# A change to a kernel

A Trainium2 kernel in raw Bass. Each change is traced through the code before it is run; then its result is given, and at the end why.

## The inputs

From the reference program:

~~~python
D_MODEL = 1024
BATCH = 1
SEQ = 1024
DEPTH = 2
DEC_BATCH = 8
DEC_SEQ = 4
PAST_LEN = 8192
PAGE_SIZE = 128
N_MIXERS = 2
BRANCH = D_MODEL
HEAD_DIM = 128
N_HEADS = BRANCH // HEAD_DIM
HEAD_DK = HEAD_DIM
HEAD_DV = HEAD_DIM
CONV_W = 3
HGRN_CHUNK = 64
N_CONV_LAYERS = (DEPTH + 1) // 2
N_HGRN_LAYERS = DEPTH // 2
RMS_EPS = 1e-6
LOG_F_FLOOR = -20.0
kernel_name = "hybrid_shortconv_hgrn2_decode_step"
_drawn_inputs = setup_inputs
def setup_inputs(seed: int = 0) -> dict:
    key = jax.random.key(seed)
    ks = jax.random.split(key, 11)
    E = BRANCH
    return {
        "x_prompt": jax.random.normal(ks[0], (BATCH, SEQ, D_MODEL), jnp.float32),
        "x_sample": jax.random.normal(ks[1], (DEC_BATCH, DEC_SEQ, D_MODEL), jnp.float32),
        "state_conv": jax.random.normal(ks[2], (N_CONV_LAYERS, DEC_BATCH, CONV_W - 1, E), jnp.float32),
        "state_hgrn": 0.5 * jax.random.normal(ks[3], (N_HGRN_LAYERS, DEC_BATCH, N_HEADS, HEAD_DK, HEAD_DV), jnp.float32),
        "norm_pre": 1.0 + 0.05 * jax.random.normal(ks[4], (DEPTH, D_MODEL), jnp.float32),
        "w_in": jax.random.normal(ks[5], (DEPTH, D_MODEL, 4 * E), jnp.float32) * D_MODEL ** -0.5,
        "conv_w": jax.random.normal(ks[6], (N_CONV_LAYERS, CONV_W, E), jnp.float32) * CONV_W ** -0.5,
        "hgrn_lb_logits": 0.5 * jax.random.normal(ks[7], (N_HGRN_LAYERS, E), jnp.float32),
        "hgrn_onorm": 1.0 + 0.05 * jax.random.normal(ks[8], (N_HGRN_LAYERS, HEAD_DV), jnp.float32),
        "w_out": jax.random.normal(ks[9], (DEPTH, E, D_MODEL), jnp.float32) * E ** -0.5,
        "norm_post": 1.0 + 0.05 * jax.random.normal(ks[10], (DEPTH, D_MODEL), jnp.float32),
    }
def setup_inputs(seed=0):
    import zlib
    import numpy as np
    out = dict(_drawn_inputs(seed))
    spreads = {}
    factors = {}
    for name, (base, spread) in spreads.items():
        noise = np.random.default_rng([zlib.crc32(name.encode()), seed]).standard_normal(out[name].shape)
        drawn = base * np.exp(spread * noise) if base else spread * noise
        out[name] = __import__('jax').numpy.asarray(drawn.astype(out[name].dtype))
    for name, factor in factors.items():
        out[name] = (out[name] * factor).astype(out[name].dtype)
    return out
~~~

## The kernel

This version passes the check below. Parts that the changes do not touch are left out, as marked.

~~~python
from contextlib import ExitStack
import concourse.bass as bass
from concourse import mybir
F32 = mybir.dt.float32
F32R = mybir.dt.float32r
U8 = mybir.dt.uint8
ALU = mybir.AluOpType
ACT = mybir.ActivationFunctionType
AX = mybir.AxisListType
P = 128
D = 1024
KT = D // P
NP = 1024
NB, NS = 8, 4
NSAMP = NB * NS
T = NP + NSAMP
CH = T // 3
NCH = 3
CK = NP // P
# ... lines 20 to 25 left out
TT = CK + 1
# ... lines 27 to 29 left out
class Events:
    def __init__(self, sem, names):
        self.sem, self.names = sem, list(names)
        self.index = {n: k for k, n in enumerate(self.names)}
        self.cursor = 0
    def now(self, name):
        assert self.names[self.cursor % len(self.names)] == name, (name, self.names[self.cursor % len(self.names)])
        self.cursor += 1
        return self.sem
    def at(self, round_, name):
        return round_ * len(self.names) + self.index[name] + 1
def build(nc, x_prompt, x_sample, state_conv, state_hgrn, norm_pre, w_in, conv_w, lb_logits, onorm,
          w_out, norm_post, y_prompt, y_sample, conv_p, conv_s, hgrn_p, hgrn_s):
    ctx = ExitStack()
    with ctx:
        def sb(name, shape, dt=F32):
            return ctx.enter_context(nc.sbuf_tensor(name, shape, dt))
        def sem(name):
            return ctx.enter_context(nc.semaphore(name))
# ... lines 49 to 59 left out
            return [reg[:, at + i * D:at + (i + 1) * D] for i in range(2)]
        ident = sb("ident", [P, P])
        cst = sb("cst", [P, 65])
        PRE, POST, CW, LBL, ONRM = 0, 2 * KT, 4 * KT, 7 * KT, 8 * KT
        lb = sb("lb", [P, 2, KT])
        eps = sb("eps", [P, 1])
        masks = {m: sb(f"mask{m}", [P, P // 2], U8) for m in MASKED}
        mask4 = sb("mask_within4", [P, P])
# ... lines 68 to 73 stand in the diff
                self.at = at
            def take(self, n):
                self.at += n
                assert self.at <= ARENA, self.at
                return arena[:, self.at - n:self.at]
        pl = Plan()
        st_x = [pl.take(D) for _ in range(3)]
        st_n = [pl.take(D) for _ in range(2)]
# ... lines 82 to 86 left out
        c_st = pl.take(KT * 2 * NB)
# ... lines 88 to 92 left out
        UL = 2 + NP
        c_u = pl.take(UL + NB * (NS + 2))
# ... lines 95 to 97 left out
        c_w = pl.take(3)
        pl = Plan()
        r_am = pl.take(CK * P)
        r_kt = pl.take((CK + 1) * P)
        r_K = pl.take(T)
        r_Q, r_f, r_q, r_kr, r_vr, r_g = [pl.take(T) for _ in range(6)]
        r_vt = pl.take((CK + 1) * P)
        r_s = pl.take(CK * P)
# ... lines 106 to 112 stand in the diff
        r_sq = r_Q
        def rows_at(at):
            return arena[:, at:at + D]
        o_x = [rows_at(i * D) for i in range(3)]
        o_n = [rows_at((3 + i) * D) for i in range(2)]
        o_t = rows_at(5 * D + 224 + T)
        o_g = rows_at(8 * T + 64)
        o_tr = [rows_at(8 * T + 64 + (1 + i) * D) for i in range(2)]
        assert 8 * T + 64 + 3 * D <= ARENA
        def o_part(i, half):
            rows = (wraw[:, 0].rearrange("p k c -> p (k c)"), wraw[:, 1].rearrange("p k c -> p (k c)"), r_q, r_vr)[i]
            return rows[:, half * HALF:(half + 1) * HALF]
        bank = [ctx.enter_context(nc.psum_tensor(f"bank{i}", [P, 512], F32)) for i in range(8)]
        x1_dram = nc.dram_tensor("x1_scratch", (T, D), F32, kind="Internal").ap()
        x_in = [sem(f"x_in{i}") for i in range(3)]
        vec_in, cst_in = sem("vec_in"), sem("cst_in")
        w_in_s = [sem(f"w_loaded{i}") for i in range(2)]
        w_hi, w_lo = sem("w_hi"), sem("w_lo")
# ... lines 131 to 137 stand in the diff
        S_DT = Events(sem("start_dve_split"), ["ta", "tb"])
        S_LO = Events(sem("start_dve_lo"), ["lo"])
        S_PE = Events(sem("start_pe"), ["ta", "tb"])
        eps_set = sem("eps_set")
        K_PE, K_DVE, K_ACT = sem("const_pe"), sem("const_dve"), sem("const_act")
        C_ACT = Events(sem("conv_act"), ["g0", "g1", "g2", "h0", "h1", "h2"])
        C_DVE = Events(sem("conv_dve"), ["st", "cw", "a0", "a1", "a2", "last", "o0", "o1", "o2", "l0", "l1", "l2"])
        tail_pe, tail_act = sem("state_pe"), sem("state_act")
        y_done, w_used, part_done, part_moved = sem("y_done"), sem("w_out_used"), sem("part_done"), sem("part_moved")
        A_PO = Events(sem("out_act"), ["s0", "s1", "sd1", "sq", "sd2"])
        V_PO = Events(sem("out_dve"), ["ms", "rs", "t0", "t1", "x1", "rs2", "xn"])
        P_TR = Events(sem("turn_pe"), ["ta", "tb"])
        V_TR = Events(sem("turn_dve"), ["ga", "gb", "lo"])
        A_TR = Events(sem("turn_act"), ["hi"])
        A_P2 = Events(sem("out2_act"), ["s0", "s1", "sd1"])
        V_P2 = Events(sem("out2_dve"), ["ms", "rs", "t0", "t1", "x"])
        V_Y = Events(sem("out2_sum"), ["y0", "y1"])
# ... lines 155 to 165 stand in the diff
        g_in = sem("norm_post_in")
        xr_in = [sem(f"residual_in{i}") for i in range(3)]
        stored = [sem(f"rows_stored{i}") for i in range(3)]
        cout = sem("conv_out")
        NW1, NW2, NW3 = 4 * KT, 5 * KT, 9 * KT
        G_IN2, G_OUT2 = 3 * NW1, 6 * NW1
        def wsrc(w, col):
# ... lines 173 to 179 left out
        def rows_of(i):
            return P if i < CK else NSAMP
# ... lines 182 to 184 left out
        def _(sp):
# ... lines 186 to 197 left out
            sp.dma_start(st_row[0:2 * NB, :], state_conv[0].rearrange("b w c -> (b w) c")).then_inc(cst_in, 16)
# ... lines 199 to 214 left out
            def x_rows(i, out):
                p, s = (y_prompt, y_sample) if out else (x_prompt, x_sample)
                return p[0, i * P:(i + 1) * P, :] if i < CK else s.rearrange("b s d -> (b s) d")
# ... lines 218 to 231 left out
            sp.dma_start(o_g, norm_post[0:1, :].broadcast_to([P, D])).then_inc(g_in, 16)
# ... lines 233 to 261 left out
            sp.dma_start(o_g, norm_post[1:2, :].broadcast_to([P, D])).then_inc(g_in, 16)
# ... lines 263 to 274 left out
        def _(pool):
            pool.memset(ident[:, :], 0.0).then_inc(pool_ev.now("id0"), 1)
            pool.wait_ge(pool_ev.sem, pool_ev.at(0, "id0"))
            pool.affine_select(out=ident[:, :], in_=ident[:, :], compare_op=ALU.not_equal, fill=1.0, base=0,
                               pattern=[[-1, P]], channel_multiplier=1).then_inc(pool_ev.now("id"), 1)
            for i, m in enumerate(MASKED):
                scr = st_ms[:, 64 * i:64 * i + 64]
                v = scr.rearrange("p (b r) -> p b r", r=m)
                nb = 64 // m
                pool.memset(scr, 1.0).then_inc(pool_ev.now(f"m{m}a"), 1)
                pool.wait_ge(pool_ev.sem, pool_ev.at(0, f"m{m}a"))
                pool.affine_select(out=v, in_=v, compare_op=ALU.is_ge, fill=0.0, base=0,
                                   pattern=[[-2 * m, nb], [0, m]], channel_multiplier=1).then_inc(pool_ev.now(f"m{m}b"), 1)
# ... lines 288 to 300 stand in the diff
            pool.affine_select(out=v, in_=v, compare_op=ALU.is_ge, fill=0.0, base=0,
                               pattern=[[-B4, P // B4], [0, B4]], channel_multiplier=1).then_inc(pool_ev.now("d1"), 1)
            pool.wait_ge(pool_ev.sem, pool_ev.at(0, "d1"))
            pool.affine_select(out=v, in_=v, compare_op=ALU.is_ge, fill=0.0, base=0,
                               pattern=[[B4, P // B4], [1, B4]], channel_multiplier=-1).then_inc(pool_ev.now("d2"), 1)
# ... lines 306 to 314 stand in the diff
                spread_v(h)
        @block.tensor
        def _(pe):
            pe.wait_ge(pool_ev.sem, pool_ev.at(0, "id"))
            pe.wait_ge(vec_in, 5 * 16)
            nc.tensor.transpose(bank[7][:, 0:65], st_vec[0:65, :], ident[0:65, 0:65]).then_inc(K_PE, 1)
            pe.wait_ge(cst_in, 16)
            for k in range(KT):
                mm = nc.tensor.transpose(bank[6][:, k * 16:(k + 1) * 16], st_row[0:16, k * P:(k + 1) * P],
                                         ident[0:16, 0:16])
                if k < NCH:
                    mm.then_inc(bank_free[k], 1)
            mm.then_inc(K_PE, 1)
            pe.wait_ge(K_DVE, 2)
            pairs = ((3, 4), (5, 6))
            def turn_input(i):
# ... lines 331 to 334 left out
                for half in range(2):
                    for k in range(4):
                        kk = half * 4 + k
                        mm = nc.tensor.transpose(bank[pairs[i % 2][half]][:, k * P:k * P + r],
                                                 st_n[i % 2][0:r, kk * P:(kk + 1) * P], ident[0:r, 0:r])
                    mm.then_inc(S_PE.now("ta" if half == 0 else "tb"), 1)
            def group(b, w, src, c, use, mid=None):
                pe.wait_ge(bank_free[b], emptied(use))
                for k in range(KT):
# ... lines 344 to 346 left out
                    for i, (wi, hi) in enumerate(((0, 0), (1, 0), (0, 1))):
                        mm = nc.tensor.matmul(bank[b][:, 0:CH], w[wi][:, k, :], rhs[hi],
                                              start=(k == 0 and i == 0), stop=(k == KT - 1 and i == 2))
                mm.then_inc(proj_done, 1)
# ... lines 351 to 373 left out
            for half in range(2):
                for k in range(4):
                    kk = half * 4 + k
                    mm = nc.tensor.transpose(bank[6 + half][0:18, k * P:(k + 1) * P],
                                             c_last[:, kk * 18:(kk + 1) * 18], ident[:, :])
                mm.then_inc(tail_pe, 1)
            def products(k, halves_, w, src, i, start, stop):
                r = rows_of(i)
                for side, terms in ((0, (0, 1)), (1, (0,))):
                    for b, half in halves_:
                        for wi in terms:
                            mm = nc.tensor.matmul(bank[b][0:r, :], src[side][:, k, i * P:i * P + r],
                                                  w[wi][:, half * HALF:(half + 1) * HALF],
                                                  start=(start and side == 0 and wi == 0), stop=(stop and side == 1))
                return mm
            def turn_rows(i):
# ... lines 390 to 393 left out
                for half, name in enumerate(("ta", "tb")):
                    for k in range(4):
                        kk = half * 4 + k
                        mm = nc.tensor.transpose(bank[6 + half][:, k * P:k * P + r],
                                                 o_n[i % 2][0:r, kk * P:(kk + 1) * P], ident[0:r, 0:r])
                    mm.then_inc(P_TR.now(name), 1)
# ... lines 400 to 409 left out
            for i in range(3):
                for k in (KT - 2, KT - 1):
                    mm = products(k, ((2 * i, 0), (2 * i + 1, 1)), wout_tile(reg_a, k), o0, i, False, k == KT - 1)
                mm.then_inc(y_done, 1)
            TURN = {(3, 3): 0, (4, 3): 1, (4, 7): 2, (5, 7): 3, (6, 3): 4, (6, 7): 5, (7, 7): 6}
            for i in range(3, TT):
                pe.wait_ge(V_PO.sem, V_PO.at(i - 3, "t1"))
                for k in range(KT):
                    b = 2 * (i % 3)
                    mm = products(k, ((b, 0), (b + 1, 1)), wout_tile(reg_a, k), o0, i, k == 0, k == KT - 1)
                    if k == KT - 1:
                        mm.then_inc(y_done, 1)
                    elif i == TT - 1 and k < 2:
                        mm.then_inc(w_used, 1)
# ... lines 424 to 426 left out
            def tokens(c, n=P):
                return slice(c * P, c * P + n)
            def level(h, m):
                b = bank[3 + LEVELS.index(m) % 2]
                if m >= 32:
                    for i in range(NP // (2 * m)):
                        at = 2 * i * m
                        mm = nc.tensor.matmul(b[0:m, i * m:(i + 1) * m], r_K[:, at:at + m], r_Q[:, at + m:at + 2 * m],
                                              start=True, stop=True)
                else:
                    for c in range(CK):
                        rhs = r_Q[:, tokens(c)].rearrange("p (b two r) -> p b two r", two=2, r=m)[:, :, 1, :]
                        mm = nc.tensor.matmul(b[:, c * 64:(c + 1) * 64].rearrange("p (b r) -> p b r", r=m),
                                              r_K[:, tokens(c)], rhs, start=True, stop=True)
                mm.then_inc(PR.now(f"L{m}"), 1)
            def turn_output(h):
                pe.wait_ge(VR.sem, VR.at(h, "ons"))
                for c in range(CK):
                    nc.tensor.transpose(bank[5 + c // 4][:, tokens(c % 4)], r_kt[:, tokens(c)], ident[:, :])
                nc.tensor.transpose(bank[7][:, 256:256 + NSAMP], r_kt[0:NSAMP, CK * P:],
                                    ident[0:NSAMP, 0:NSAMP]).then_inc(ot_done, 1)
            def rec(h, s, last):
                if s == 0:
                    if last is not None:
                        turn_output(last)
                elif s == 1:
                    for c in range(NCH):
# ... lines 454 to 462 stand in the diff
                        nc.tensor.matmul(bank[3 + c // 4][:, tokens(c % 4)], r_K[:, tokens(c)], r_Q[:, tokens(c)],
                                         start=True, stop=True)
                    nc.tensor.matmul(bank[7][0:NSAMP, 0:NSAMP], r_K[:, NP:], r_Q[:, NP:], start=True,
                                     stop=True).then_inc(PR.now("dg"), 1)
# ... lines 467 to 475 stand in the diff
                    nc.tensor.matmul(bank[7][0:NSAMP, 0:P], r_as[0:NSAMP, :], r_vt[0:NSAMP, CK * P:],
                                     start=True, stop=False)
                    for b in range(NB):
                        mm = nc.tensor.matmul(bank[7][0:NSAMP, 0:P], r_qb[:, b * NSAMP:(b + 1) * NSAMP], r_s[:, tokens(b)],
                                              start=False, stop=(b == NB - 1))
                    mm.then_inc(PR.now("os"), 1)
# ... lines 482 to 492 stand in the diff
                    level(h, 32)
                elif s == 7:
                    pe.wait_ge(VR.sem, VR.at(h, "w32"))
                    level(h, 64)
                elif s == 8:
                    pe.wait_ge(VR.sem, VR.at(h, "w64"))
                    for c in range(CK):
                        mm = nc.tensor.transpose(bank[5 + c // 4][:, tokens(c % 4)], r_K[:, tokens(c)], ident[:, :])
                    mm.then_inc(PR.now("kt"), 1)
                elif s == 9:
                    pe.wait_ge(AR.sem, AR.at(h, "kt"))
                    for c in range(CK):
                        mm = nc.tensor.matmul(bank[5 + c // 4][:, tokens(c % 4)], r_kt[:, tokens(c)], r_vt[:, tokens(c)],
                                              start=True, stop=True)
                    mm.then_inc(PR.now("u"), 1)
                elif s == 10:
                    pe.wait_ge(VR.sem, VR.at(h, f"s{CK - 1}"))
                    for c in range(CK):
                        dst = bank[3 + c // 4][:, tokens(c % 4)]
                        mm = nc.tensor.matmul(dst, r_am[:, tokens(c)], r_vt[:, tokens(c)], start=True, stop=(c == 0))
                        if c:
                            mm = nc.tensor.matmul(dst, r_Q[:, tokens(c)], r_s[:, tokens(c - 1)], start=False, stop=True)
                        if c % 4 == 3:
                            mm.then_inc(PR.now(f"o{c // 4}"), 1)
# ... lines 517 to 528 left out
            def iteration(j, last):
                base = NW2 - 1 + 4 * j
                for t in range(4):
                    runs = list(tile(base + t, (1 + t) % 2, bank_use(base + t)))
# ... lines 533 to 538 left out
            def part(n, ks):
# ... lines 540 to 544 left out
                for k in ks:
                    mm = products(k, ((n % 3, n % 2),), wout_tile(reg_b, k), o1, n // 2, k == 0, k == KT - 2)
                if ks[-1] == KT - 2:
                    mm.then_inc(part_done, 1)
# ... lines 549 to 588 left out
        def _(act):
            A = nc.scalar.activation
            def split_hi(s, half, used, dst=None):
                act.wait_ge(w_in_s[s], half * 16)
                act.wait_ge(proj_done, used)
                A(wsplit[:, s, 0] if dst is None else dst, wraw[:, s], ACT.Copy).then_inc(w_hi, 1)
            def normalise(i):
                r = P if i < 8 else NSAMP
# ... lines 597 to 599 left out
                A(st_scr[0:r, :], st_x[i % 3][0:r, :], ACT.Square,
                  accum_out=small[0:r, i:i + 1]).then_inc(S_AN.now("sq"), 1)
                act.wait_ge(S_AN.sem, S_AN.at(i, "sq"))
                A(small[0:r, 16 + i:17 + i], small[0:r, i:i + 1], ACT.Sqrt, bias=eps[0:r, :],
                  scale=1.0 / D).then_inc(S_AN.now("sd"), 1)
            def move_v(c):
                act.wait_ge(proj_done, 2 * c + 1)
                A(c_v[:, c * CH:(c + 1) * CH], bank[c][:, 0:CH], ACT.Copy).then_inc(bank_free[c], 1)
# ... lines 608 to 610 left out
            for i in range(9):
                r = P if i < 8 else NSAMP
# ... lines 613 to 617 left out
                A(halves(reg_a)[0][:, :, i * P:i * P + r], st_t[i % 2].rearrange("p (k t) -> p k t", k=KT)[:, :, 0:r],
                  ACT.Copy).then_inc(S_AT.now("hi"), 1)
# ... lines 620 to 622 left out
            A(st_lb[:, 1], st_lb[:, 0], ACT.Exp).then_inc(K_ACT, 1)
            move_v(2)
            act.wait_ge(S_LO.sem, S_LO.at(8, "lo"))
            def conv_tiles(j, first=False):
                for t in range(1 if first else 0, 4):
                    n3 = 12 * j + 3 * t
                    split_hi((t + 1) % 2, j * 2 + ((t + 1) // 2 + 1), n3 + 1)
                    if t == 0:
                        for c in range(NCH):
                            act.wait_ge(proj_done, n3 + (c + 1))
                            A(c_v[:, c * CH:(c + 1) * CH], bank[c][:, 0:CH], ACT.Copy).then_inc(bank_free[c], 1)
                    if t == 3:
                        for c in range(NCH):
                            act.wait_ge(proj_done, n3 + (c + 1))
                            A(c_g[:, c * CH:(c + 1) * CH], bank[c][:, 0:CH], ACT.Sigmoid).then_inc(C_ACT.now(f"g{c}"), 1)
                        for c in range(NCH):
                            act.wait_ge(C_DVE.sem, C_DVE.at(j, f"o{c}"))
                            A(reg_b[:, bass.ds(j * T + c * CH, CH)], c_o[:, c * CH:(c + 1) * CH],
                              ACT.Copy).then_inc(C_ACT.now(f"h{c}"), 1)
# ... lines 642 to 644 left out
            for half in range(2):
                act.wait_ge(tail_pe, 2)
                A(c_last18[0:18, half * 512:(half + 1) * 512], bank[6 + half][0:18, :], ACT.Copy).then_inc(tail_act, 1)
            def square(src, dst, ev, name, col, r):
                A(dst[0:r, :], src, ACT.Square, accum_out=small[0:r, col:col + 1]).then_inc(ev.now(name), 1)
            def col(n, what):
                return 8 * (n % 2) + ("a", "b", "ms", "sd", "rs", "ms2", "sd2", "rs2").index(what)
            def root(n, src, dst, r, scale=1.0 / D):
                return A(small[0:r, col(n, dst):col(n, dst) + 1], small[0:r, col(n, src):col(n, src) + 1], ACT.Sqrt,
# ... lines 654 to 662 left out
            def turned_hi(i):
                r = rows_of(i)
                act.wait_ge(V_TR.sem, V_TR.at(i, "gb"))
                A(halves(reg_b)[0][:, :, i * P:i * P + r], o_tr[i % 2].rearrange("p (k t) -> p k t", k=KT)[:, :, 0:r],
                  ACT.Copy).then_inc(A_TR.now("hi"), 1)
            def evac(kind, c, done, h):
                act.wait_ge(proj_done, done)
                src = bank[c][:, 0:CH]
                cols = slice(c * CH, (c + 1) * CH)
                if kind == "q":
                    if h is not None and c == 0:
                        act.wait_ge(VR.sem, VR.at(h, "qc"))
                    A(r_q[:, cols], src, ACT.Sigmoid).then_inc(q_sig, 1)
                elif kind == "z":
                    A(r_g[:, cols], src, ACT.Sigmoid).then_inc(z_sig, 1)
                elif kind == "v":
                    A(r_vr[:, cols], src, ACT.Copy).then_inc(bank_free[c], 1)
                else:
                    A(r_f[:, cols], src, ACT.Sigmoid)
                    A(r_kr[:, cols], src, ACT.Sigmoid, scale=-1.0).then_inc(bank_free[c], 1)
# ... lines 683 to 688 left out
            for i in range(TT):
                r = rows_of(i)
                act.wait_ge(V_PO.sem, V_PO.at(i, "ms"))
                root(i, "ms", "sd", r).then_inc(A_PO.now("sd1"), 1)
# ... lines 693 to 707 left out
            def turn_hi(h):
                act.wait_ge(o_rdy, h + 1)
                A(reg_a[:, bass.ds(h * T, T)], r_o, ACT.Copy).then_inc(o_hi, 1)
            states = r_s.rearrange("p (b v) -> p b v", b=NB)
            def rec(h, s, last):
                if s == 1:
                    if last is None:
                        act.wait_ge(V_TR.sem, V_TR.at(TT - 1, "lo"))
                    else:
# ... lines 717 to 722 stand in the diff
                    if last is not None:
# ... lines 724 to 730 stand in the diff
                    act.wait_ge(AR.sem, AR.at(h, "os"))
                    A(bank[7][0:NSAMP, P:2 * P], r_os[0:NSAMP, :], ACT.Square,
                      accum_out=small[0:NSAMP, CK:CK + 1]).then_inc(AR.now("sqs"), 1)
                elif s == 7:
                    act.wait_ge(VR.sem, VR.at(h, "snew"))
                    act.dma_start(hgrn_s[0, :, bass.ds(h, 1)].rearrange("b h k v -> k (b h) v"), states).then_inc(s0_out, 16)
                elif s == 8:
                    act.wait_ge(PR.sem, PR.at(h, "kt"))
                    for half in range(2):
                        ins = A(r_kt[:, half * 512:(half + 1) * 512], bank[5 + half][:, :], ACT.Copy)
                    ins.then_inc(AR.now("kt"), 1)
                elif s == 10:
                    act.wait_ge(PR.sem, PR.at(h, "o1"))
                    for half in range(2):
                        A(r_sq[:, half * 512:(half + 1) * 512], bank[3 + half][:, :], ACT.Square).then_inc(AR.now(f"sq{half}"), 1)
                    act.wait_ge(VR.sem, VR.at(h, "r1"))
                    A(small[:, 16:16 + CK], small[:, 0:CK], ACT.Sqrt, bias=eps[:, :], scale=1.0 / P).then_inc(AR.now("sd"), 1)
                    A(small[0:NSAMP, 16 + CK:17 + CK], small[0:NSAMP, CK:CK + 1], ACT.Sqrt, bias=eps[0:NSAMP, :],
                      scale=1.0 / P).then_inc(AR.now("sds"), 1)
                    act.wait_ge(VR.sem, VR.at(h, f"s{CK - 1}"))
                    act.dma_start(hgrn_p[0, 0, bass.ds(h, 1)].rearrange("h k v -> k (h v)"),
                                  r_s[:, (CK - 1) * P:]).then_inc(sp_out, 16)
# ... lines 753 to 773 left out
            def move_parts(first, last):
                for n in range(first, last):
                    act.wait_ge(part_done, n + 1)
                    A(o_part(n // 2, n % 2), bank[n % 3][:, :], ACT.Copy).then_inc(part_moved, 1)
# ... lines 778 to 807 left out
            for n in range(TT):
# ... lines 809 to 811 left out
                root(n, "ms", "sd", r).then_inc(A_P2.now("sd1"), 1)
        @block.vector
        def _(dve):
            V = nc.vector
            def split_lo(count, s, dst=None, hi=None):
                dve.wait_ge(w_hi, count)
                d, h = (wsplit[:, s, 1], wsplit[:, s, 0]) if dst is None else (dst, hi)
                V.tensor_tensor(d, wraw[:, s], h.bitcast(F32), ALU.subtract).then_inc(w_lo, 1)
# ... lines 820 to 825 left out
            V.tensor_tensor(st_lb[:, 0], cst[:, LBL:LBL + KT], cst[:, LBL:LBL + KT], ALU.subtract).then_inc(K_DVE, 1)
            def normalise(i):
                r = P if i < 8 else NSAMP
                dve.wait_ge(S_AN.sem, S_AN.at(i, "sd"))
# ... lines 830 to 836 left out
            def start_lo(i):
                r = P if i < 8 else NSAMP
                dve.wait_ge(S_AT.sem, S_AT.at(i, "hi"))
                V.tensor_tensor(h_lo[:, :, i * P:i * P + r], st_t[i % 2].rearrange("p (k t) -> p k t", k=KT)[:, :, 0:r],
                                h_hi[:, :, i * P:i * P + r].bitcast(F32), ALU.subtract).then_inc(S_LO.now("lo"), 1)
            normalise(0)
            for i in range(9):
                r = P if i < 8 else NSAMP
# ... lines 845 to 849 left out
                for half, name in enumerate(("ta", "tb")):
                    dve.wait_ge(S_PE.sem, S_PE.at(i, name))
                    src = bank[((3, 4), (5, 6))[i % 2][half]][:, :].rearrange("p (k t) -> p k t", k=4)[:, :, 0:r]
                    g = cst[:, PRE + 4 * half:PRE + 4 * half + 4].unsqueeze(2).broadcast_to([P, 4, r])
# ... lines 854 to 864 left out
            V.tensor_tensor(lb[:, 0], st_lb[:, 3], st_lb[:, 3], ALU.subtract).then_inc(K_DVE, 1)
            dve.wait_ge(K_DVE, 6)
            V.tensor_scalar(lb[:, 1], lb[:, 0], -1.0, 1.0, ALU.mult, ALU.add).then_inc(K_DVE, 1)
            dve.wait_ge(pool_ev.sem, pool_ev.at(0, "qb0"))
# ... lines 869 to 871 left out
            us = c_u[:, UL:].rearrange("p (b s) -> p b s", b=NB)
            accs = c_acc[:, NP:].rearrange("p (b s) -> p b s", b=NB)
            def conv_tiles(j, first=False):
                for t in range(4):
# ... lines 876 to 878 left out
                    if t == 0:
                        V.tensor_copy(us[:, :, 0:2], c_st[:, bass.ds(j * 2 * NB, 2 * NB)]
                                      .rearrange("p (b w) -> p b w", b=NB)).then_inc(C_DVE.now("st"), 1)
# ... lines 882 to 884 left out
                    if t == 1:
                        for c in range(NCH):
                            dve.wait_ge(proj_done, 2 * c + 2 if first else n3 + (c + 1))
                            dve.wait_ge(bank_free[c], emptied(4 * j + 1))
                            a, b = c * CH, min((c + 1) * CH, NP)
                            ins = V.tensor_tensor(c_u[:, 2 + a:2 + b], bank[c][:, 0:b - a], c_v[:, a:b], ALU.mult)
                            if c == NCH - 1:
                                ins = V.tensor_tensor(us[:, :, 2:], bank[c][:, b - a:CH].rearrange("p (b s) -> p b s", b=NB),
                                                      c_v[:, b:].rearrange("p (b s) -> p b s", b=NB), ALU.mult)
# ... lines 894 to 897 left out
                        V.tensor_scalar(c_acc[:, 0:NP], c_u[:, 0:NP], c_w[:, 0:1], None, ALU.mult)
                        V.tensor_scalar(accs, us[:, :, 0:NS], c_w[:, 0:1], None, ALU.mult).then_inc(C_DVE.now("a0"), 1)
                        for w in (1, 2):
                            dve.wait_ge(C_DVE.sem, C_DVE.at(j, f"a{w - 1}"))
                            V.scalar_tensor_tensor(c_acc[:, 0:NP], c_u[:, w:w + NP], c_w[:, w:w + 1], c_acc[:, 0:NP],
                                                   ALU.mult, ALU.add)
                            V.scalar_tensor_tensor(accs, us[:, :, w:w + NS], c_w[:, w:w + 1], accs, ALU.mult,
                                                   ALU.add).then_inc(C_DVE.now(f"a{w}"), 1)
                        V.tensor_copy(c_last[:, bass.ds(j * 18, 2)], c_u[:, NP:NP + 2])
                        V.tensor_copy(c_last[:, bass.ds(j * 18 + 2, 16)].rearrange("p (b w) -> p b w", b=NB),
                                      us[:, :, NS:]).then_inc(C_DVE.now("last"), 1)
                    if t == 2:
                        dve.wait_ge(C_DVE.sem, C_DVE.at(j, "a2"))
                        for c in range(NCH):
                            dve.wait_ge(proj_done, n3 + (c + 1))
                            cols = slice(c * CH, (c + 1) * CH)
                            V.tensor_tensor(c_acc[:, cols], bank[c][:, 0:CH], c_acc[:, cols], ALU.mult).then_inc(bank_free[c], 1)
                    if t == 3:
                        for c in range(NCH):
                            dve.wait_ge(C_ACT.sem, C_ACT.at(j, f"g{c}"))
                            cols = slice(c * CH, (c + 1) * CH)
# ... lines 919 to 921 left out
                        for c in range(NCH):
                            dve.wait_ge(C_ACT.sem, C_ACT.at(j, f"h{c}"))
                            V.tensor_tensor(reg_b[:, bass.ds(KT * T + c * CH + j * T, CH)], c_o[:, c * CH:(c + 1) * CH],
                                            reg_b[:, bass.ds(j * T + c * CH, CH)].bitcast(F32),
                                            ALU.subtract).then_inc(C_DVE.now(f"l{c}"), 1)
# ... lines 927 to 929 left out
            def col(n, what, r):
                at = 8 * (n % 2) + ("a", "b", "ms", "sd", "rs", "ms2", "sd2", "rs2").index(what)
                return small[0:r, at:at + 1]
            def scaled_y(n, r, V_ev, A_ev, sources, x_ready):
# ... lines 934 to 936 left out
                V.reciprocal(col(n, "rs", r), col(n, "sd", r)).then_inc(V_ev.now("rs"), 1)
                dve.wait_ge(V_ev.sem, V_ev.at(n, "rs"))
                for half in range(2):
                    part = slice(half * HALF, (half + 1) * HALF)
# ... lines 941 to 945 left out
            def turned(i):
# ... lines 947 to 951 left out
                for half, (name, g_name) in enumerate((("ta", "ga"), ("tb", "gb"))):
# ... lines 953 to 955 left out
                    g = cst[:, first:first + 4].unsqueeze(2).broadcast_to([P, 4, r])
                    V.tensor_tensor(dst[:, 4 * half:4 * half + 4, 0:r], src, g, ALU.mult).then_inc(V_TR.now(g_name), 1)
            def turned_lo(i):
# ... lines 959 to 961 left out
                V.tensor_tensor(hl[:, :, i * P:i * P + r], o_tr[i % 2].rearrange("p (k t) -> p k t", k=KT)[:, :, 0:r],
                                hh[:, :, i * P:i * P + r].bitcast(F32), ALU.subtract).then_inc(V_TR.now("lo"), 1)
# ... lines 964 to 991 left out
            def level(h, m):
                dve.wait_ge(VR.sem, VR.at(h, f"u{m // 2}"))
                dve.wait_ge(PR.sem, PR.at(h, f"L{m}"))
                nb = NP // (2 * m)
                kl, _ = pairs(r_K[:, 0:NP], m)
                _, qr = pairs(r_Q[:, 0:NP], m)
                tt = r_tt[:, 0:NP // 2].rearrange("p (b two r) -> p b two r", two=2, r=m // 2)[:, :, :, 0]
                tl, tr = tt[:, :, 0], tt[:, :, 1]
                V.tensor_tensor(qr, qr, tl.unsqueeze(2).broadcast_to([P, nb, m]), ALU.mult)
                V.tensor_tensor(kl, kl, tr.unsqueeze(2).broadcast_to([P, nb, m]), ALU.mult).then_inc(VR.now(f"w{m}"), 1)
                b = bank[3 + LEVELS.index(m) % 2]
                if m >= 32:
                    for i in range(64 // m):
                        rows, cols = slice(2 * i * m, (2 * i + 1) * m), slice((2 * i + 1) * m, (2 * i + 2) * m)
                        dst = r_am[rows, :].rearrange("p (c t) -> p c t", c=CK)[:, :, cols]
                        ins = V.tensor_copy(dst, b[0:m, :].rearrange("p (c t) -> p c t", c=CK)[:, :, i * m:(i + 1) * m])
                else:
                    dst = r_am.rearrange("p (c b two r) -> p c b two r", c=CK, two=2, r=m)[:, :, :, 1, :]
                    shape = [P, CK, 64 // m, m]
                    mask = masks[m][:, :].rearrange("p (b r) -> p b r", r=m)
                    ins = V.copy_predicated(dst, mask.unsqueeze(1).broadcast_to(shape),
                                            b[:, :].rearrange("p (c b r) -> p c b r", c=CK, r=m))
                ins.then_inc(VR.now(f"c{m}"), 1)
                dve.wait_ge(VR.sem, VR.at(h, f"w{m}"))
                V.tensor_tensor(tl, tl, tr, ALU.mult).then_inc(VR.now(f"u{m}"), 1)
            def every(ap, n, i):
                return ap.rearrange("p (b n) -> p b n", n=n)[:, :, i]
            def prepare(h):
# ... lines 1020 to 1025 stand in the diff
                V.tensor_scalar(r_f, r_f, lbh[:, 1:2], lbh[:, 0:1], ALU.mult, ALU.add).then_inc(VR.now("fa"), 1)
                dve.wait_ge(VR.sem, VR.at(h, "fa"))
                V.tensor_scalar(r_f, r_f, F_FLOOR, None, ALU.max).then_inc(VR.now("f"), 1)
                dve.wait_ge(VR.sem, VR.at(h, "f"))
                V.tensor_tensor(r_tt[:, :], every(r_f, 2, 0), every(r_f, 2, 1), ALU.mult).then_inc(VR.now("tt"), 1)
            def gate(h):
                dve.wait_ge(ot_done, h + 1)
                for a, b, src in ((0, 512, bank[5][:, :]), (512, NP, bank[6][:, :]), (NP, T, bank[7][:, 256:256 + NSAMP])):
                    ins = V.scalar_tensor_tensor(r_o[:, a:b], src, cst[:, ONRM:ONRM + 1], r_g[:, a:b], ALU.mult, ALU.mult)
                ins.then_inc(o_rdy, 1)
            def turn_lo(h):
                dve.wait_ge(o_hi, h + 1)
                V.tensor_tensor(reg_a[:, bass.ds(h * T + KT * T, T)], r_o, reg_a[:, bass.ds(h * T, T)].bitcast(F32),
                                ALU.subtract).then_inc(o_lo, 1)
            def rec(h, s, last):
                inv_f = r_am[:, 0:T // 2].rearrange("p (b two) -> p b two", two=2)
                inv_t = r_am[:, T // 2:3 * T // 4]
                if s == 0:
                    if last is not None:
                        gate(last)
                    dve.wait_ge(VR.sem, VR.at(h, "tt"))
                    V.reciprocal(inv_f, r_f.rearrange("p (b n) -> p b n", n=B4)[:, :, 1:3]).then_inc(VR.now("rf"), 1)
                    V.reciprocal(inv_t, every(r_tt[:, :], 2, 1)).then_inc(VR.now("rt"), 1)
                elif s == 1:
                    dve.wait_ge(VR.sem, VR.at(h, "rt"))
                    for ap, i, factor, name in ((r_Q, 0, inv_f[:, :, 0], "q0"), (r_Q, 2, every(r_f, B4, 2), "q2"),
                                                (r_Q, 3, every(r_tt[:, :], 2, 1), "q3"),
                                                (r_K, 0, every(r_f, B4, 1), "k0"), (r_K, 2, inv_f[:, :, 1], "k2"),
# ... lines 1054 to 1059 stand in the diff
                elif s == 3:
                    dve.wait_ge(PR.sem, PR.at(h, "dg"))
                    dve.wait_ge(VR.sem, VR.at(h, "k3"))
                    for half in range(2):
                        ins = V.tensor_tensor(r_am[:, half * 512:(half + 1) * 512].rearrange("p (c t) -> p c t", c=4),
                                              bank[3 + half][:, :].rearrange("p (c t) -> p c t", c=4),
                                              mask4[:, :].unsqueeze(1).broadcast_to([P, 4, P]), ALU.mult)
                    ins.then_inc(VR.now("am"), 1)
                    V.tensor_tensor(r_as[:, :], bank[7][0:NSAMP, 0:NSAMP], mask4[0:NSAMP, 0:NSAMP],
                                    ALU.mult).then_inc(VR.now("as"), 1)
                    four = [ap.rearrange("p (b n) -> p b n", n=B4) for ap in (r_Q, r_K)]
                    for i, ap in enumerate(four):
                        ins = V.tensor_tensor(ap, ap, every(r_tt[:, :], 2, i).unsqueeze(2).broadcast_to([P, T // B4, B4]),
                                              ALU.mult)
                    ins.then_inc(VR.now("w2"), 1)
                    dve.wait_ge(VR.sem, VR.at(h, "w2"))
                    V.tensor_tensor(every(r_tt[:, :], 2, 0), every(r_tt[:, :], 2, 0), every(r_tt[:, :], 2, 1),
# ... lines 1077 to 1083 stand in the diff
                    dve.wait_ge(PR.sem, PR.at(h, "us"))
                    dve.wait_ge(VR.sem, VR.at(h, "u2"))
                    st = r_s.rearrange("p (b v) -> p b v", b=NB)
                    tot = r_tt[:, NP // 2:].rearrange("p (b two) -> p b two", two=2)[:, :, 0]
                    V.tensor_tensor(st, st, tot.unsqueeze(2).broadcast_to([P, NB, P]), ALU.mult).then_inc(VR.now("ss"), 1)
                    dve.wait_ge(VR.sem, VR.at(h, "ss"))
                    for half, name in enumerate(("sn0", "snew")):
                        V.tensor_tensor(r_s[:, half * 512:(half + 1) * 512], r_s[:, half * 512:(half + 1) * 512],
                                        bank[5 + half][:, :], ALU.add).then_inc(VR.now(name), 1)
                    level(h, 64)
                elif s == 9:
                    dve.wait_ge(PR.sem, PR.at(h, "u"))
                    dve.wait_ge(s0_out, h * 16 + 16)
                    for c in range(CK):
                        cols = slice(c * P, (c + 1) * P)
# ... lines 1099 to 1106 left out
                elif s == 10:
                    for half in range(2):
                        dve.wait_ge(AR.sem, AR.at(h, f"sq{half}"))
                        V.tensor_reduce(small[:, 4 * half:4 * half + 4], r_sq[:, half * 512:(half + 1) * 512]
                                        .rearrange("p (c v) -> p c v", c=4), AX.X, ALU.add).then_inc(VR.now(f"r{half}"), 1)
                    dve.wait_ge(AR.sem, AR.at(h, "sd"))
                    V.reciprocal(small[:, 32:32 + CK], small[:, 16:16 + CK]).then_inc(VR.now("rs"), 1)
                    dve.wait_ge(AR.sem, AR.at(h, "sds"))
                    V.reciprocal(small[0:NSAMP, 32 + CK:33 + CK], small[0:NSAMP, 16 + CK:17 + CK]).then_inc(VR.now("rss"), 1)
                    dve.wait_ge(VR.sem, VR.at(h, "rss"))
                    for half in range(2):
                        V.tensor_tensor(r_kt[:, half * 512:(half + 1) * 512].rearrange("p (c v) -> p c v", c=4),
                                        bank[3 + half][:, :].rearrange("p (c v) -> p c v", c=4),
                                        small[:, 32 + 4 * half:36 + 4 * half].unsqueeze(2).broadcast_to([P, 4, P]),
                                        ALU.mult).then_inc(VR.now(f"on{half}"), 1)
                    V.tensor_scalar(r_kt[0:NSAMP, CK * P:], r_os[0:NSAMP, :], small[0:NSAMP, 32 + CK:33 + CK], None,
                                    ALU.mult).then_inc(VR.now("ons"), 1)
            def evac(kind, c, j):
                sig, buf = (q_sig, r_q) if kind == "q" else (z_sig, r_g)
                cols = slice(c * CH, (c + 1) * CH)
# ... lines 1127 to 1177 left out
_OUTS = [(1, NP, D), (NB, NS, D), (1, 1, 2, D), (1, NB, 2, D), (1, 1, KT, P, P), (1, NB, KT, P, P)]
# ... lines 1179 to 1193 left out
~~~

## The check

Each version is built for the chip and then run in the instruction-level simulator with its race detector on. The run must end, and the outputs must be finite and agree with the reference within bounds. A version can fail by a data race, a semaphore race, a deadlock, NaN or inf, wrong values, a read of memory that it has not written, or a refusal by the build. The simulator fills memory that was never written with NaN and refuses most reads of bytes that still belong to an earlier tile.

## Change 1, to the kernel above

~~~diff
--- before.py
+++ after.py
@@ -68,6 +68,7 @@
         bmask = sb("bmask", [P, NB])
         small = sb("small", [P, 48])
         ARENA = 11744
+        arena_at = nc.sbuf_base
         arena = sb("arena", [P, ARENA])
         class Plan:
             def __init__(self, at=0):
@@ -106,7 +107,12 @@
         assert pl.at <= ARENA
         r_tt = sb("r_tt", [P, T // 2])
         r_qb = sb("r_qb", [P, NB * (NSAMP + NS)])
+        os_at = nc.sbuf_base
         r_os = sb("r_os", [P, P])
+        STK = 3 * NSAMP
+        k_stk = r_os
+        v_stk = nc.alloc_sbuf_tensor_at("v_stacked", [P, P], F32R, offset=os_at)
+        kv_stk = nc.alloc_sbuf_tensor_at("kv_stacked", [P, (CK + 1) * P], F32R, offset=arena_at + 4 * CK * P)
         r_as = sb("r_as", [NSAMP, NSAMP])
         lbh = sb("lbh", [P, 2])
         r_o = r_kr
@@ -131,7 +137,7 @@
         proj_done = sem("proj_done")
         bank_free = [sem(f"bank_free{i}") for i in range(3)]
         pool_ev = Events(sem("pool_ev"), ["id0", "id"] + [f"m{m}{s}" for m in MASKED for s in "abc"]
-                         + ["b0", "b1", "b2", "d0", "d1", "d2", "qb0"])
+                         + [f"b{g}{s}" for g in range(3) for s in "abc"] + ["d0", "d1", "d2", "qb0"])
         S_AN = Events(sem("start_act_norm"), ["sq", "sd"])
         S_AT = Events(sem("start_act_split"), ["hi"])
         S_DN = Events(sem("start_dve_norm"), ["rs", "xn"])
@@ -155,11 +161,11 @@
         q_sig, z_sig = sem("q_sig"), sem("z_sig")
         PR = Events(sem("rec_pe"), ["vt", "dg", "L4", "kst", "L8", "os", "L16", "us", "L32", "L64",
                                     "kt", "u", "o0", "o1"])
-        VR = Events(sem("rec_dve"), ["lb", "qc", "k", "fa", "f", "tt", "rf", "rt", "q0", "q2", "q3", "k0", "k2", "k3",
-                                     "vs", "am", "as", "w2", "u2", "qb", "w4", "c4", "u4", "w8", "c8", "u8", "w16", "c16", "u16", "w32", "c32", "u32", "ss",
+        VR = Events(sem("rec_dve"), ["lb", "v3", "qc", "k", "fa", "f", "tt", "rf", "rt", "q0", "q2", "q3", "k0", "k2", "k3",
+                                     "vl", "vs", "am", "as", "w2", "u2", "qb", "k3c", "kl", "w4", "c4", "u4", "w8", "c8", "u8", "w16", "c16", "u16", "w32", "c32", "u32", "ss",
                                      "sn0", "snew", "w64", "c64", "u64"]
                     + [f"s{c}" for c in range(CK)] + ["r0", "r1", "rs", "rss", "on0", "on1", "ons"])
-        AR = Events(sem("rec_act"), ["vt", "kts", "os", "sqs", "kt", "sq0", "sq1", "sd", "sds"])
+        AR = Events(sem("rec_act"), ["vh", "vt", "kts", "os", "sqs", "kt", "sq0", "sq1", "sd", "sds"])
         pool_rec = sem("rec_pool")
         ot_done, o_rdy, o_hi, o_lo = sem("ot_done"), sem("o_rdy"), sem("o_hi"), sem("o_lo")
         s0_in, s0_out, sp_out = sem("s0_in"), sem("s0_out"), sem("sp_out")
@@ -288,13 +294,16 @@
                 pool.wait_ge(pool_ev.sem, pool_ev.at(0, f"m{m}b"))
                 pool.affine_select(out=v, in_=v, compare_op=ALU.is_ge, fill=0.0, base=m - 1,
                                    pattern=[[2 * m, nb], [0, m]], channel_multiplier=-1).then_inc(pool_ev.now(f"m{m}c"), 1)
-            pool.memset(bmask[:, :], 1.0).then_inc(pool_ev.now("b0"), 1)
-            pool.wait_ge(pool_ev.sem, pool_ev.at(0, "b0"))
-            pool.affine_select(out=bmask[:, :], in_=bmask[:, :], compare_op=ALU.is_ge, fill=0.0, base=0,
-                               pattern=[[-NS, NB]], channel_multiplier=1).then_inc(pool_ev.now("b1"), 1)
-            pool.wait_ge(pool_ev.sem, pool_ev.at(0, "b1"))
-            pool.affine_select(out=bmask[:, :], in_=bmask[:, :], compare_op=ALU.is_ge, fill=0.0, base=NS - 1,
-                               pattern=[[NS, NB]], channel_multiplier=-1).then_inc(pool_ev.now("b2"), 1)
+            for g in range(3):
+                own = bmask[g * NSAMP:(g + 1) * NSAMP, :]
+                pool.memset(own, 1.0).then_inc(pool_ev.now(f"b{g}a"), 1)
+                pool.wait_ge(pool_ev.sem, pool_ev.at(0, f"b{g}a"))
+                pool.affine_select(out=own, in_=own, compare_op=ALU.is_ge, fill=0.0, base=0,
+                                   pattern=[[-NS, NB]], channel_multiplier=1).then_inc(pool_ev.now(f"b{g}b"), 1)
+                pool.wait_ge(pool_ev.sem, pool_ev.at(0, f"b{g}b"))
+                pool.affine_select(out=own, in_=own, compare_op=ALU.is_ge, fill=0.0, base=NS - 1,
+                                   pattern=[[NS, NB]], channel_multiplier=-1).then_inc(pool_ev.now(f"b{g}c"), 1)
+            pool.wait_ge(pool_ev.sem, pool_ev.at(0, "b2c"))
             pool.memset(mask4[:, :], 1.0).then_inc(pool_ev.now("d0"), 1)
             pool.wait_ge(pool_ev.sem, pool_ev.at(0, "d0"))
             v = mask4[:, :].rearrange("p (b r) -> p b r", r=B4)
@@ -306,9 +315,9 @@
             pool.memset(r_qb[:, :], 0.0).then_inc(pool_ev.now("qb0"), 1)
             def spread_v(h):
                 pool.wait_ge(VR.sem, VR.at(h, "vs"))
-                pool.tensor_tensor(r_kt[0:NSAMP, 0:NB * P].rearrange("p (b v) -> p b v", b=NB),
-                                   r_vt[0:NSAMP, CK * P:].unsqueeze(1).broadcast_to([NSAMP, NB, P]),
-                                   bmask[0:NSAMP, :].unsqueeze(2).broadcast_to([NSAMP, NB, P]),
+                pool.tensor_tensor(kv_stk[0:STK, 0:NB * P].rearrange("p (b v) -> p b v", b=NB),
+                                   v_stk[0:STK, :].bitcast(F32).unsqueeze(1).broadcast_to([STK, NB, P]),
+                                   bmask[0:STK, :].unsqueeze(2).broadcast_to([STK, NB, P]),
                                    ALU.mult).then_inc(pool_rec, 1)
             spread_v(0)
             with pool.Fori(1, KT) as h:
@@ -454,9 +463,10 @@
                         pe.wait_ge(bank_free[c], emptied(bank_use(NW2) + 2 + 4 * h))
                     if last is not None:
                         pe.wait_ge(o_rdy, last + 1)
+                    pe.wait_ge(VR.sem, VR.at(h, "v3"))
                     for c in range(CK):
                         nc.tensor.transpose(bank[5 + c // 4][:, tokens(c % 4)], r_vr[:, tokens(c)], ident[:, :])
-                    nc.tensor.transpose(bank[7][0:NSAMP, 128:256], r_vr[:, NP:], ident[:, :]).then_inc(PR.now("vt"), 1)
+                    nc.tensor.transpose(bank[7][0:STK, 128:256], r_vt[:, CK * P:CK * P + STK], ident[:, :]).then_inc(PR.now("vt"), 1)
                 elif s == 3:
                     pe.wait_ge(VR.sem, VR.at(h, "vs"))
                     for c in range(CK):
@@ -467,9 +477,11 @@
                 elif s == 4:
                     pe.wait_ge(VR.sem, VR.at(h, "w2"))
                     level(h, 4)
-                    nc.tensor.transpose(bank[7][0:NSAMP, 0:P], r_K[:, NP:], ident[:, :]).then_inc(PR.now("kst"), 1)
+                    pe.wait_ge(VR.sem, VR.at(h, "k3c"))
+                    nc.tensor.transpose(bank[7][0:STK, 0:P], k_stk[:, 0:STK], ident[:, :]).then_inc(PR.now("kst"), 1)
                 elif s == 5:
                     pe.wait_ge(AR.sem, AR.at(h, "kts"))
+                    pe.wait_ge(VR.sem, VR.at(h, "kl"))
                     pe.wait_ge(s0_in, h * 16 + 16)
                     pe.wait_ge(VR.sem, VR.at(h, "w4"))
                     level(h, 8)
@@ -482,11 +494,10 @@
                 elif s == 6:
                     pe.wait_ge(VR.sem, VR.at(h, "w8"))
                     level(h, 16)
-                    pe.wait_ge(pool_rec, h + 1)
                     pe.wait_ge(AR.sem, AR.at(h, "vt"))
                     for half in range(2):
-                        mm = nc.tensor.matmul(bank[5 + half][:, :], r_kt[0:NSAMP, CK * P:],
-                                              r_kt[0:NSAMP, half * 512:(half + 1) * 512], start=True, stop=True)
+                        mm = nc.tensor.matmul(bank[5 + half][:, :], kv_stk[0:STK, CK * P:],
+                                              kv_stk[0:STK, half * 512:(half + 1) * 512], start=True, stop=True)
                     mm.then_inc(PR.now("us"), 1)
                 elif s == MID:
                     pe.wait_ge(VR.sem, VR.at(h, "w16"))
@@ -717,6 +728,7 @@
                         act.wait_ge(sp_out, h * 16)
                     act.dma_start(states, state_hgrn[0, :, bass.ds(h, 1)].rearrange("b h k v -> k (b h) v")).then_inc(s0_in, 16)
                     act.wait_ge(PR.sem, PR.at(h, "vt"))
+                    A(v_stk[0:STK, :], bank[7][0:STK, P:2 * P], ACT.Copy).then_inc(AR.now("vh"), 1)
                     for half in range(2):
                         ins = A(r_vt[:, half * 512:(half + 1) * 512], bank[5 + half][:, :], ACT.Copy)
                     ins.then_inc(AR.now("vt"), 1)
@@ -724,7 +736,8 @@
                         turn_hi(last)
                 elif s == 4:
                     act.wait_ge(PR.sem, PR.at(h, "kst"))
-                    A(r_kt[0:NSAMP, CK * P:], bank[7][0:NSAMP, 0:P], ACT.Copy).then_inc(AR.now("kts"), 1)
+                    act.wait_ge(pool_rec, h + 1)
+                    A(kv_stk[0:STK, CK * P:], bank[7][0:STK, 0:P], ACT.Copy).then_inc(AR.now("kts"), 1)
                 elif s == 5:
                     act.wait_ge(PR.sem, PR.at(h, "os"))
                     A(r_os[0:NSAMP, :], bank[7][0:NSAMP, 0:P], ACT.Copy).then_inc(AR.now("os"), 1)
@@ -1020,6 +1033,8 @@
                 V.tensor_copy(lbh[:, :].unsqueeze(2), lb[:, :, bass.ds(h, 1)]).then_inc(VR.now("lb"), 1)
                 for c in range(NCH):
                     dve.wait_ge(bank_free[c], emptied(bank_use(NW2) + 3 + 4 * h))
+                V.tensor_copy(r_vt[:, CK * P:CK * P + STK].rearrange("p (g t) -> p g t", g=3),
+                              r_vr[:, NP:].unsqueeze(1).broadcast_to([P, 3, NSAMP])).then_inc(VR.now("v3"), 1)
                 V.tensor_copy(r_Q, r_q).then_inc(VR.now("qc"), 1)
                 dve.wait_ge(VR.sem, VR.at(h, "lb"))
                 V.tensor_scalar(r_K, r_kr, lbh[:, 1:2], None, ALU.mult).then_inc(VR.now("k"), 1)
@@ -1054,6 +1069,10 @@
                                                 (r_K, 3, inv_t, "k3")):
                         V.tensor_tensor(every(ap, B4, i), every(ap, B4, i), factor, ALU.mult).then_inc(VR.now(name), 1)
                     dve.wait_ge(PR.sem, PR.at(h, "vt"))
+                    dve.wait_ge(AR.sem, AR.at(h, "vh"))
+                    third = slice(2 * NSAMP, 3 * NSAMP)
+                    V.tensor_tensor(v_stk[third, :], bank[7][third, P:2 * P], v_stk[third, :].bitcast(F32),
+                                    ALU.subtract).then_inc(VR.now("vl"), 1)
                     V.tensor_copy(r_vt[0:NSAMP, CK * P:], bank[7][0:NSAMP, P:2 * P]).then_inc(VR.now("vs"), 1)
                     if last is not None:
                         turn_lo(last)
@@ -1077,7 +1096,15 @@
                                     ALU.mult).then_inc(VR.now("u2"), 1)
                     V.tensor_copy(r_qb[:, :].rearrange("p (b s) -> p b s", b=NB)[:, :, 0:NS],
                                   r_Q[:, NP:].rearrange("p (b s) -> p b s", b=NB)).then_inc(VR.now("qb"), 1)
+                    dve.wait_ge(pool_rec, h + 1)
+                    V.tensor_copy(k_stk[:, 0:STK].rearrange("p (g t) -> p g t", g=3),
+                                  r_K[:, NP:].unsqueeze(1).broadcast_to([P, 3, NSAMP])).then_inc(VR.now("k3c"), 1)
                 elif 4 <= s <= 6:
+                    if s == 4:
+                        dve.wait_ge(AR.sem, AR.at(h, "kts"))
+                        second = slice(NSAMP, 2 * NSAMP)
+                        V.tensor_tensor(kv_stk[second, CK * P:], bank[7][second, 0:P],
+                                        kv_stk[second, CK * P:].bitcast(F32), ALU.subtract).then_inc(VR.now("kl"), 1)
                     level(h, 1 << (s - 2))
                 elif s == 7:
                     level(h, 32)
~~~

### Trace

1. Hunks in order:
   - `arena_at = nc.sbuf_base` is recorded before the arena.
   - `os_at` is recorded before `r_os`. `k_stk` is `r_os`, `v_stk` is F32R over the same bytes, and `kv_stk` is F32R [128,1152] at arena byte 4096.
   - `pool_ev` gets nine `b` names. PR keeps its names, VR gains `v3`, `vl`, `k3c`, `kl`, and AR gains `vh`.
   - `bmask` is built in three 32-partition groups. `spread_v` covers 96 partitions.
   - PE s1 transposes 96 columns of `r_vt`. PE s4 transposes `k_stk`. PE s5 waits `kl`. PE s6 loses its `pool_rec` wait and reads `kv_stk`.
   - ACT s1 adds `vh`. ACT s4 waits `pool_rec` and copies 96 rows.
   - DVE `prepare` adds `v3`, s1 adds `vl`, s3 adds `k3c`, s4 adds `kl`.

2. Addresses. `r_am` takes elements 0..1023 and `r_kt` 1024..2175. `4 * CK * P` is 4096 bytes, which is element 1024, and the width (CK+1)*P = 1152 matches `r_kt`. Could `nc.sbuf_base` differ from the real start through padding? The tensors just before are 32 bytes (`bmask`) and 192 bytes (`small`), then 2112 (`r_tt`) and 1152 (`r_qb`). All are multiples of 32. The allocator's alignment is not printed, but nothing here shows a gap. No space is added.

3. Event orders.
   - Pool emits b0a, b0b, b0c, b1a and so on to b2c, then d0, which matches the comprehension.
   - DVE emits lb, v3, qc in `prepare`; k3, vl, vs in s1; qb, k3c in s3; kl, then w4 in s4. That is the list order.
   - ACT emits vh, vt, kts.
   The `now` assertions hold.

4. Masks. For g = 0, 1, 2 the slices start at partitions 0, 32, 64. The select counts channels from its operand's start, so base 0 and NS-1 give row 4b..4b+3 to column b in each group. Rows 96..127 of `bmask` stay unwritten, and `bmask[0:STK]` never reads them. Each select waits for the write before it, as the Trainium skill (GPSIMD Engine Reference) requires where different cores are involved.

5. Arithmetic. ACT `vh` rounds all three V groups to hi; `vl` makes rows 64..95 equal v - hi. ACT `kts` rounds all three K groups; `kl` makes rows 32..63 equal k - hi. The contraction over 96 rows gives khi·vhi + klo·vhi + khi·vlo, missing only klo·vlo. Pool multiplies already rounded values by 0 or 1. K is copied after `w2` and `level` changes only 0:NP, so the values are those the old transpose read. Finite and accurate.

6. Does `v3` hit live bytes? `r_vt` starts at 2176 + 7*1056 = 9568, so v3 writes 10592..10687.
   - At h = 0 the previous owner is `o_tr[1]`, 10560..11583, last used by turn i = 7. Its readers are ACT hi(7) and DVE lo(7), and the projections whose `bank_free` v3 awaits need all turned rows.
   - At h = 3 the last reader of `r_vt[0:32, 1024:]` is the `os` matmul of head 2. DVE waited `us` in s7 of head 2, and `us` follows `os`. `lb` is first in the VR round, so `prepare(3)` comes after `ons` of head 2.
   - Its source `r_vr` is covered by the `emptied(... + 3 + 4 * h)` wait, one use later than the one PE awaits for V.
   No live bytes are hit.

7. V path at h. PE waits `v3` and transposes [128,96] into bank 7 rows 0..95, columns 128..255. ACT waits `vt` before `vh`. DVE waits `vt` and `vh`, reads rows 64..95, then rows 0..31 for `vs`. Can ACT and DVE meet in bank 7? ACT goes on to banks 5 and 6 after vh, and PE writes bank 7 again only behind `vs`. Ordered, so the PSUM page's collision rule is met.

8. Bytes of `r_os` over one head.
   - vh writes them. The preceding reader is `ons` of h-1, ordered through v3 and vt.
   - vl modifies them, and Pool reads them after `vs`.
   - k3c overwrites them after `dve.wait_ge(pool_rec, h + 1)`.
   - PE reads 96 fully written columns after `k3c`.
   - ACT writes the real `r_os` after PR `os`, which is later than `kst`.
   `k3c` also stands behind a wait on `w2`, which covers vl and the r_K products. Every transition has a wait.

9. Bytes of `r_kt`. Pool now writes rows 0..95 of columns 0..1023 after `vs`; `vs` followed `vt`, which PE issues after `turn_output` of h-1. ACT writes the last 128 columns after `kst`. For h = 0, rows 32..95 held `o_x` rows whose stores share the DMAs of rows 0..31, already a hazard for the old write.

   The removed block: is PE s6 still behind Pool? PE s5 waits `kts`, and ACT issued kts after `act.wait_ge(pool_rec, h + 1)`. The lost wait is implied transitively. PE s5 also waits `kl`, so `klo` is present. ACT rewrites `r_kt` at s8 after `kt`, later than `us`.

10. Bank 7 in s4. PE writes rows 0..95, columns 0..127 after `w2`, by which time DVE has read the `as` product. ACT reads all 96 rows, then DVE reads rows 32..63 after `kts`. The next PE write there, `os`, follows the `kl` wait. `level(h, 8)` works in the other banks.

11. Legality. `kl` and `vl` have one PSUM input and one SBUF input in the same quadrant. Pool touches only SBUF. The s6 matmul has both operands F32R, 96 rows, 512 output columns, one bank. Each writer of `kv_stk` and of `v_stk` writes under the F32R name; transposes stay F32 on F32.

12. Cycles. Chain: DVE s3 waits `pool_rec`, and Pool waits `vs` from DVE s1. PE s4 waits k3c from DVE s3; ACT s4 waits kst from PE s4 and Pool; DVE s4 waits kts; PE s5 waits kl. No loop. DVE s1 waits vh, while ACT s1 needs vt, whose inputs precede. One new coupling is that DVE stops at s4 for ACT's s4. Projection work interleaved between the steps is left out. DVE s4 already waited for PE's `L4`, so only ACT's placement before s4 could matter, and nothing printed makes it depend on DVE work after s4.

13. Weighing. No fault was reached. The riskiest access is the reuse of `r_os` for V then K while Pool may still read it, closed by the `pool_rec` wait before `k3c`. The remaining doubts are the alias offsets and the unseen interleave around DVE's wait on `kts`. The forecast is a pass.

Verdict before the run: it passes the check (chance of passing: 80 in 100).

### Result

The version passed the check. It also gave the right result on a Trainium2 chip.

## Why change 1 passed

A near version failed with a data race:

~~~text
RaceCondition: Serialization hazard (Pool instruction with Q7 core 0 writing SBUF partitions 64-79 then Pool instruction with Q7 core 4 writing SBUF partitions 64-79): the earlier instruction is Pool instruction #25 and engine Pool is only synchronized with Pool instructions through #24 when the current instruction issues; two Q7 cores both reading, or both writing, the same 16 SBUF partitions at the same time can corrupt data and hang the Pool engine (seen on trn2 hardware). Make the Pool engine wait for the earlier instruction's completion before it issues the current one.
Earlier instruction:
[cut]
~~~

From that version to this one:

~~~diff
--- before.py
+++ after.py
@@ -304,4 +304,5 @@
                 pool.affine_select(out=own, in_=own, compare_op=ALU.is_ge, fill=0.0, base=NS - 1,
                                    pattern=[[NS, NB]], channel_multiplier=-1).then_inc(pool_ev.now(f"b{g}c"), 1)
+            pool.wait_ge(pool_ev.sem, pool_ev.at(0, "b2c"))
             pool.memset(mask4[:, :], 1.0).then_inc(pool_ev.now("d0"), 1)
             pool.wait_ge(pool_ev.sem, pool_ev.at(0, "d0"))
~~~

The change builds `bmask` in three groups, `own = bmask[g * NSAMP:(g + 1) * NSAMP, :]`, and then fills `mask4[:, :]` on all 128 partitions. In a Pool compute instruction the Q7 cores count from the operand's start partition. The last group starts at 64, so core 0 serves 64-79 in its final `affine_select`. In `pool.memset(mask4[:, :], 1.0)`, which starts at 0, core 4 serves 64-79. The bytes differ, but the 16 partitions are the same.

The Trainium skill's GPSIMD page says that consecutive Pool instructions are no barrier between cores. The rule that two cores must not both write the same 16 partitions at once comes from the message.

The line that keeps it right is `pool.wait_ge(pool_ev.sem, pool_ev.at(0, "b2c"))`. The near version differs only by its absence, and its message names core 0 and then core 4 writing 64-79. The part naming the buffers is cut, so the pair is likely the `b2c` select and the `mask4` memset.

Inside the loop, the waits on `b{g}a` and `b{g}b` cover every earlier increment. The `c` select of one group and the memset of the next start 32 partitions apart, so their cores share no 16-partition block.

The trace in hindsight. Steps 5, 8 and 9 closed the data path, and step 8 the reuse of `r_os`. The place the near version broke was missed. Step 4 stops at "Each select waits for the write before it", which is true, but it leaves out the wait between the last select and the `mask4` memset, and step 1 does not list that added line. Step 13 ranks the `r_os` reuse as riskiest without weighing the Pool core overlap. Steps 2 and 12 rested on unseen allocator alignment and interleaving. The pass settles those doubts for this build, and the chip gave the right result.

To carry over. Where a change makes a Pool instruction start at a partition other than 0, map the Q7 cores from that start and check for a completion wait or an explicit drain before the next Pool instruction that puts another core on the same 16 partitions, both reading or both writing, even in a different buffer.
